# Two-sequence trunk with recurrent mixing, latent attention and gated feed-forward

A Trainium2 kernel in Tile, and a series of changes to it. Each change is traced through the code, then its result is given.

The kernel runs one trunk layer over two sequences of 512 rows: norm, projections, a recurrent mixer and softmax attention driven as interleaved Python generators, then an output projection and a gated feed-forward. Most matrix products split each operand into a high and a low F32R part and sum three TensorE products in PSUM. The feed-forward forms `gate_up(j)` for 22 column tiles by a seven-product block scheme: `a_blocks` yields weight quarters and their sums and differences, and `prod` multiplies them with the operands `B11` to `T4`. Weights arrive through `nc.sync.dma_start`, and ScalarE, VectorE and GpSimd prepare operands, while ScalarE and VectorE drain PSUM. Tiles come from tagged pools with a fixed number of slots; semaphores derived from each tile's reads and writes order the engines, and a slot passes on when all accessors of its tile are done.

## The inputs

The reference program's inputs, by name, type and shape:

~~~text
x_prompt: float32 [1, 512, 1024]
x_sample: float32 [1, 512, 1024]
norm_mix_g: float32 [1, 1024]
w_in: float32 [1, 1024, 4416]
shift_mu: float32 [1, 2, 1952]
decay_w2: float32 [1, 2, 64, 512]
decay_w0: float32 [1, 2, 512]
iclr_a2: float32 [1, 2, 64, 512]
iclr_a0: float32 [1, 2, 512]
gate_g2: float32 [1, 160, 512]
k_k: float32 [1, 512]
k_a: float32 [1, 512]
r_k: float32 [1, 8, 64]
gn_g: float32 [1, 512]
gn_b: float32 [1, 512]
w_oa: float32 [1, 512, 1024]
q_norm_g: float32 [1, 256]
w_uq: float32 [1, 256, 768]
kv_norm_g: float32 [1, 128]
w_ukv: float32 [1, 128, 1024]
w_ob: float32 [1, 512, 1024]
w_out: float32 [1, 1024, 1024]
norm_ffn_g: float32 [1, 1024]
w_gu: float32 [1, 1024, 5632]
w_down: float32 [1, 2816, 1024]
final_norm_g: float32 [1024]
~~~

## The kernel

This version passes the check below. Parts that the changes do not touch are left out, as marked.

~~~python
import math
from contextlib import ExitStack
import numpy as np
import concourse.bass as bass
import concourse.tile as tile
from concourse import mybir
from concourse._compat import with_exitstack
F32 = mybir.dt.float32
F32R = mybir.dt.float32r
AF = mybir.ActivationFunctionType
ALU = mybir.AluOpType
AX = mybir.AxisListType
PSUM = bass.MemoryType.PSUM
DRAM = bass.MemoryType.DRAM
P = 128
NB = 2
S = 512
D = 1024
KD = D // P
FF = 2816
NFF = FF // P
CH = 64
NCH = S // CH
NPAIR = 4
KAPPA = math.exp(-0.5)
RMS_EPS = 1e-6
GN_EPS = 64e-5
QSCALE = 96 ** -0.5
C_GMIX, C_GFFN, C_MU0, C_MU1, C_KK, C_KA, C_RK, C_GNG, C_GNB, C_W0, C_A0, C_QG, C_KVG = (
    0, 8, 16, 32, 48, 52, 56, 60, 64, 68, 76, 84, 86)
NCOL = 87
NF = 4
NST = 1
PSTAG = ("mg", 2)
ALAG = 2
NSTART = 27
L1, L2, L3 = 0.8, 0.7, 0.9
TL = 42
SLACK = 1.4
SLS = 1.4
PB = (4, 1)
PCE = lambda nc: nc.gpsimd
PRE = lambda nc: nc.vector
QLE = lambda nc: nc.vector
NT = 2
NBLK = 5
TCARGS = dict(schedule_with_timeline_sim=True)
LSPLIT = lambda nc: ((nc.gpsimd, 0, 16),)
T_W, T_A, T_G, T_X, T_R, T_K, T_V = 0, 1, 2, 3, 4, 8, 12
@with_exitstack
def trunk(ctx, tc, outs, x, w_in, w2, g2, w_uq, w_ukk, w_ukv, w_oab, w_out, w_gu, w_down,
          cols, fng, ident, te, to, mask2, reset, blk64, blk2):
    nc = tc.nc
    out_p, out_s = outs
    def pool(stack, name, bufs=1, **kw):
        return stack.enter_context(tc.tile_pool(name=name, bufs=bufs, reuse_waits="tile", **kw))
    def ppool(stack, name, bufs=1):
        return stack.enter_context(tc.tile_pool(name=name, bufs=bufs, space=PSUM, reuse_waits="tile"))
    pe = {"cost": 0.0, "now": 0.0, "pin": False}
    def pin(ins, cost):
        if pe["pin"]:
            tc.keep_in_program_order(ins)
        pe["cost"] += cost
    def mm(out, lhsT, rhs, start=True, stop=True, **kw):
        n = math.prod(rhs.shape[1:]) * (1 if rhs.dtype == F32R else 4) / 2400
        pin(nc.tensor.matmul(out, lhsT, rhs, start=start, stop=stop, **kw), n if out.shape[0] > 64 else n / 2)
    def tr4(ps, src):
        for t in range(4):
            pin(nc.tensor.transpose(ps[:, t * P:(t + 1) * P], src(t), idn), P / 1200)
    def split(hi, lo, src, eng=None):
        nc.scalar.copy(hi, src)
        (eng or nc.vector).tensor_sub(lo, src, hi)
    def mm3(out, whi, wlo, xhi, xlo, start=True, stop=True, **kw):
        mm(out, whi, xhi, start=start, stop=False, **kw)
        yield 0
        mm(out, whi, xlo, start=False, stop=False, **kw)
        yield 0
        mm(out, wlo, xhi, start=False, stop=stop, **kw)
        yield 0
    const = pool(ctx, "const")
    dram = pool(ctx, "dram", space=DRAM)
    col = const.tile([P, NCOL], F32, name="col")
    nc.sync.dma_start(col, cols)
    idn = const.tile([P, P], F32, name="idn")
    nc.sync.dma_start(idn, ident)
    def cc(i, n=1, rows=slice(0, P)):
        return col[rows, i:i + n]
    c0 = const.tile([P, 16], F32, name="c0")
    half = const.tile([P, 16], F32, name="half")
    oka = const.tile([P, 4], F32, name="oka")
# ... lines 91 to 94 left out
    ones = const.tile([P, 1], F32, name="ones")
    nc.gpsimd.memset(ones, 1.0)
    mhalf = const.tile([P, 16], F32, name="mhalf")
    nc.gpsimd.memset(mhalf, -0.5)
    rwkv_in = [[dram.tile([P, 8, S], F32, name=f"rwkv_in{b}{p}") for p in range(NPAIR)] for b in range(NB)]
    gate_d = [[dram.tile([P, 2, S], F32, name=f"gate_d{b}{j}") for j in range(KD)] for b in range(NB)]
    o_d = [[dram.tile([P, S], F32, name=f"o_d{b}{p}") for p in range(NPAIR)] for b in range(NB)]
    y_d = [[dram.tile([P, S], F32, name=f"y_d{b}{p}") for p in range(NPAIR)] for b in range(NB)]
    def rstd_cols(dst, ss, n, scale, eps):
        nc.vector.tensor_scalar(dst, ss, scale, eps, op0=ALU.mult, op1=ALU.add)
        nc.gpsimd.tensor_tensor(dst, dst, mhalf[:, :n], op=ALU.pow)
    def row_stats(pp, sq, nh, name):
        ps = pp.tile([P, 512], F32, tag="mg", name=f"ss_{name}")
        sel = blk2sb if nh == 2 else ones
        for t in range(4):
            mm(ps[:, t * nh:(t + 1) * nh], sq[:, t * P:(t + 1) * P], sel)
        return ps[:, :4 * nh]
    def bcast_rows(sp, pp, rn, nh, name, rbtag):
        rb = sp.tile([P, S], F32, tag=rbtag[0], bufs=rbtag[1], name=f"rb_{name}")
        rb = rb.rearrange("p (t h c) -> p t h c", t=4, h=nh)
        nc.scalar.copy(rb, rn.rearrange("p (t h) -> p t h", t=4).unsqueeze(3).to_broadcast([P, 4, nh, P // nh]))
        ps = pp.tile([P, 512], F32, tag="mg", name=f"rbp_{name}")
        tr4(ps, lambda t: rb[:, t].rearrange("p h c -> p (h c)"))
        return ps
    def drive(threads):
        threads = [[off, g, 0.0] for off, g in threads]
        pe["pin"] = True
        while threads:
# ... lines 123 to 133 left out
            try:
                with tc.high_priority(offset=run[0]):
                    r = next(run[1])
            except StopIteration:
# ... lines 138 to 146 left out
    cp = pool(ctx, "c2")
    msk = cp.tile([P, P], F32, name="msk")
    nc.sync.dma_start(msk, mask2)
    rst = cp.tile([P, S], F32, name="rst")
    nc.sync.dma_start(rst, reset)
    b64 = cp.tile([P, P], F32, name="b64")
    nc.sync.dma_start(b64, blk64)
    blk2sb = cp.tile([P, 2], F32, name="blk2sb")
    nc.sync.dma_start(blk2sb, blk2)
    front = ctx.enter_context(ExitStack())
    psf = ppool(front, "psf")
    def pf(name):
        return psf.tile([P, S], F32, tag="f", bufs=NF, name=name)
    def mg(name):
        return psf.tile([P, S], F32, tag="mg", bufs=2, name=name)
    class _MG:
        def tile(self, shape, dt, tag=None, name=None):
            return mg(name)
    class _PS:
        def tile(self, shape, dt, tag=None, name=None):
            return psf.tile([P, S], F32, tag=PSTAG[0], bufs=PSTAG[1], name=name)
    class _PF:
        def tile(self, shape, dt, tag=None, name=None):
            return pf(name)
    e_d = [dram.tile([32, CH, CH], F32, name=f"e_d{i}") for i in range(2)]
    nt_d = [dram.tile([32, CH, CH], F32, name=f"nt_d{i}") for i in range(2)]
    bo_d = [[dram.tile([P, S], F32, name=f"bo_d{b}{p}") for p in range(NPAIR)] for b in range(NB)]
    mla_d = [dram.tile([P, 3, S], F32, name=f"mla_d{b}") for b in range(NB)]
    kr_d = [dram.tile([64, S], F32, name=f"kr_d{b}") for b in range(NB)]
    done = set()
    solved = {}
    hst = ctx.enter_context(ExitStack())
    hp = pool(hst, "h", side="right")
    h_hi = [hp.tile([P, KD, S], F32R, name=f"h_hi{b}") for b in range(NB)]
    h_lo = [hp.tile([P, KD, S], F32R, name=f"h_lo{b}") for b in range(NB)]
    wp = pool(hst, "w1", side="right")
    def norm_T(t, xt, sp, newps, gcol, hi, lo, name):
        ss = sp.tile([P, 1], F32, tag="nss", bufs=4, name=f"nss_{name}{t}")
        ht = sp.tile([P, D], F32, tag="nh", bufs=2, name=f"nh_{name}{t}")
        nc.scalar.activation(ht, xt, AF.Square, accum_out=ss)
        rstd_cols(ss, ss, 1, 1.0 / D, RMS_EPS)
        nc.vector.tensor_scalar_mul(ht, xt, ss)
        ts = slice(t * P, (t + 1) * P)
        for g in range(2):
            ps = newps(f"nt_{name}{t}{g}")
            tr4(ps, lambda i: ht[:, (g * 4 + i) * P:(g * 4 + i + 1) * P])
            gs = slice(g * 4, (g + 1) * 4)
            sc = sp.tile([P, 4, P], F32, tag="nsc", bufs=2, name=f"nsc_{name}{t}{g}")
# ... lines 195 to 198 left out
    def proj(ti, name):
        res = [pf(f"pj_{name}{b}") for b in range(NB)]
        wt = []
        for q in range(2):
            raw = wp.tile([P, 4 * P], F32, tag="wraw", bufs=2, name=f"wraw_{name}{q}")
            nc.sync.dma_start(raw, w_in[ti][:, q * 512:(q + 1) * 512])
            hi = wp.tile([P, 4 * P], F32R, tag="whi", bufs=2, name=f"whi_{name}{q}")
            lo = wp.tile([P, 4 * P], F32R, tag="wlo", bufs=2, name=f"wlo_{name}{q}")
            split(hi, lo, raw)
            wt.append((hi, lo))
        for b in range(NB):
            for k in range(KD):
# ... lines 211 to 215 left out
    def sh(name):
        return wp.tile([P, S], F32, tag="sh", bufs=2, name=name)
    def shifted(out, ps, ti, rows=slice(0, P)):
        nc.scalar.activation(out[rows], ps[rows], AF.Copy, scale=c0[rows, ti:ti + 1])
        nc.vector.scalar_tensor_tensor(out=out[rows, 1:S], in0=ps[rows, 0:S - 1], scalar=cc(C_MU0 + ti, 1, rows),
                                       in1=out[rows, 1:S], op0=ALU.mult, op1=ALU.add)
        nc.vector.scalar_tensor_tensor(out=out[rows, 0:S - 1], in0=ps[rows, 1:S], scalar=cc(C_MU1 + ti, 1, rows),
                                       in1=out[rows, 0:S - 1], op0=ALU.mult, op1=ALU.add)
    def rkv_tiles(p):
        for i, ti in enumerate((T_R, T_K, T_V)):
            for b, ps in enumerate((yield from proj(7 + 3 * p + i, f"rkv{p}{i}"))):
                t = sh(f"shr{p}{i}{b}")
                shifted(t, ps, ti + p)
                nc.sync.dma_start(rwkv_in[b][p][:, i], t)
    def gate_tile(j, e):
        for b, ps in enumerate((yield from proj(19 + 2 * j + e, f"gt{j}{e}"))):
            t = sh(f"gtt{j}{e}{b}")
            nc.scalar.activation(t, ps, AF.Tanh, scale=0.5)
            nc.sync.dma_start(gate_d[b][j][:, e], t)
    def mla_tiles():
        for i in range(3):
            for b, ps in enumerate((yield from proj(i, f"mla{i}"))):
                t = sh(f"mla{i}{b}")
                nc.scalar.copy(t, ps)
                nc.sync.dma_start(mla_d[b][:, i], t)
    with ExitStack() as s0:
        xp = pool(s0, "xp")
        xts = []
        for b in range(NB):
            xt = []
            for t in range(4):
                xtile = xp.tile([P, D], F32, tag="x", bufs=8, name=f"x{b}{t}")
                (nc.sync, nc.scalar)[t % 2 if b == 0 else 0].dma_start(xtile, x[b, t * P:(t + 1) * P, :])
                xt.append(xtile)
            xts.append(xt)
        for b in range(NB):
            for t in range(4):
                norm_T(t, xts[b][t], xp, mg, C_GMIX, h_hi[b], h_lo[b], f"m{b}")
    def lora_phase():
        with ExitStack() as sl:
            lp = pool(sl, "lora")
            lw = [[lp.tile([P, S], F32R, name=f"lw{b}{i}") for i in range(2)] for b in range(NB)]
            la = [[lp.tile([P, S], F32R, name=f"la{b}{i}") for i in range(2)] for b in range(NB)]
            lg = [[lp.tile([P, S], F32R, name=f"lg{b}{i}") for i in range(2)] for b in range(NB)]
            lx = [[lp.tile([P, S], F32R, name=f"lx{b}{i}") for i in range(2)] for b in range(NB)]
            tosb = lp.tile([64, S], F32, name="tosb")
# ... lines 262 to 291 left out
            w2hi = lp.tile([P, 4, S], F32R, name="w2hi")
            w2lo = lp.tile([P, 4, S], F32R, name="w2lo")
            g2hi = lp.tile([P, 2, S], F32R, name="g2hi")
            g2lo = lp.tile([P, 2, S], F32R, name="g2lo")
            for i in range(4):
                t = lp.tile([P, S], F32, tag="raw", bufs=2, name=f"w2raw{i}")
                nc.sync.dma_start(t, w2[i])
                split(w2hi[:, i], w2lo[:, i], t)
            for i in range(2):
                t = lp.tile([P, S], F32, tag="raw", bufs=2, name=f"g2raw{i}")
                nc.sync.dma_start(t, g2[i])
                split(g2hi[:, i], g2lo[:, i], t)
            for p in range(NPAIR):
                for b in range(NB):
                    sl_p = slice(p * P, (p + 1) * P)
                    for i in range(4):
# ... lines 308 to 310 left out
                        t = lp.tile([P, S], F32, tag="lut", bufs=4, name=f"lut{b}{p}{i}")
# ... lines 312 to 320 left out
                    t = lp.tile([P, S], F32, tag="lut", bufs=4, name=f"lugt{b}{p}")
# ... lines 322 to 326 left out
    def attn_norms(ap, b):
        def nsq(nm):
            return ap.tile([P, S], F32, tag="nsq", bufs=1, name=nm)
        def normed(i0, n, gcol, dsts, nm):
            pq = ap.tile([P, n, S], F32, tag="pq", name=f"pq{nm}")
            nc.sync.dma_start(pq, mla_d[b][:, i0:i0 + n])
            rn = ap.tile([P, 8], F32, tag="rn", bufs=2, name=f"rn{nm}")
            for i in range(n):
                sq = nsq(f"sq{nm}{i}")
                nc.scalar.activation(sq, pq[:, i], AF.Square)
                yield 10 if i == 0 else 1.5
                ps = pf(f"ss_{nm}{i}")
                for t in range(4):
                    mm(ps[:, t:t + 1], sq[:, t * P:(t + 1) * P], ones)
                nc.scalar.copy(rn[:, i * 4:i * 4 + 4], ps[:, :4])
            if n == 2:
                nc.vector.tensor_add(rn[:, :4], rn[:, :4], rn[:, 4:])
            rstd_cols(rn[:, :4], rn[:, :4], 4, 1.0 / (n * P), RMS_EPS)
            yield 4
            rb = bcast_rows(ap, _PF(), rn[:, :4], 1, nm, ("qf", 1))
            for i in range(n):
                t = nsq(f"nf{nm}{i}")
                nc.vector.scalar_tensor_tensor(out=t, in0=pq[:, i], scalar=cc(gcol + i), in1=rb,
                                               op0=ALU.mult, op1=ALU.mult)
                split(*dsts[i], t)
            yield 1
        qn = [[ap.tile([P, S], F32R, tag=f"qn{i}{j}", name=f"qn{b}{i}{j}") for j in range(2)] for i in range(2)]
        yield from normed(0, 2, C_QG, qn, f"q{b}")
        kvn = [ap.tile([P, S], F32R, tag=f"kvn{j}", name=f"kvn{b}{j}") for j in range(2)]
        yield from normed(2, 1, C_KVG, [kvn], f"k{b}")
        return qn, kvn
    def attn_v(ap, b, kvn):
        wv = ap.tile([P, S], F32, tag="pr", bufs=ALAG + 1, name=f"wv{b}")
        nc.sync.dma_start(wv, w_ukv)
        wvh = ap.tile([P, S], F32R, tag="qh", bufs=2, name=f"wvh{b}")
        wvl = ap.tile([P, S], F32R, tag="ql", bufs=2, name=f"wvl{b}")
        split(wvh, wvl, wv)
        vt = ap.tile([P, 4, S], F32, tag="vt", name=f"vt{b}")
# ... lines 365 to 370 left out
        kr = ap.tile([64, S], F32, tag="pr", bufs=ALAG + 1, name=f"kr{b}")
        nc.sync.dma_start(kr, kr_d[b])
        kt = [[ap.tile([P, S], F32R, tag=f"kt{e}{j}", name=f"kt{b}{e}{j}") for j in range(2)] for e in range(2)]
# ... lines 374 to 378 left out
    def attn_k(ap, b, p, kvn):
        wk = ap.tile([P, P], F32, tag="wk", bufs=2, name=f"wk{b}{p}")
        nc.sync.dma_start(wk, w_ukk[p])
        wkh = ap.tile([P, P], F32R, tag="wkh", bufs=2, name=f"wkh{b}{p}")
        wkl = ap.tile([P, P], F32R, tag="wkl", bufs=2, name=f"wkl{b}{p}")
        split(wkh, wkl, wk)
        ps = pf(f"kps{b}{p}")
        yield from mm3(ps, wkh, wkl, kvn[0], kvn[1])
        return ps
    def attn_kt(kt, ps):
        for e in range(2):
            rows = slice(0, 64) if e == 0 else slice(64, 128)
            nc.scalar.copy(kt[e][0][rows], ps[rows])
            nc.vector.tensor_sub(kt[e][1][rows], ps[rows], kt[e][0][rows])
    def attn_q(ap, b, hd, qn, tab):
        wq = ap.tile([P, 2 * P], F32, tag="wq", bufs=2, name=f"wq{b}{hd}")
        nc.sync.dma_start(wq, w_uq[hd])
        wqh = ap.tile([P, 2 * P], F32R, tag="wqh", bufs=2, name=f"wqh{b}{hd}")
        wql = ap.tile([P, 2 * P], F32R, tag="wql", bufs=2, name=f"wql{b}{hd}")
# ... lines 398 to 402 left out
        qf = ap.tile([P, S], F32, tag="qf", bufs=1, name=f"qf{b}{hd}")
        nc.vector.tensor_mul(qf, ps, tab[hd % 2])
        qh = ap.tile([P, S], F32R, tag="qh", bufs=2, name=f"qh{b}{hd}")
        ql = ap.tile([P, S], F32R, tag="ql", bufs=2, name=f"ql{b}{hd}")
        split(qh, ql, qf, QLE(nc))
        return qh, ql, pe["now"] + pe["cost"] + 2.6
    def attention(ap, tab):
        pending = []
        def finish():
# ... lines 412 to 427 left out
            ob = ap.tile([P, S], F32, tag="pr", bufs=ALAG + 1, name=f"ob{b}{p}")
# ... lines 429 to 431 left out
        for b in range(NB):
# ... lines 433 to 437 left out
            for hd in range(8):
                qh, ql, at = q
                e = hd % 2
                if e == 0:
                    pT = [ap.tile([P, 4, S], F32, tag="pT", bufs=2, name=f"pT{b}{hd + i}") for i in range(2)]
                for qb in range(4):
# ... lines 444 to 447 left out
                    mx = ap.tile([P, 4], F32, tag="mx", bufs=4, name=f"mx{b}{hd}{qb}")
                    nc.vector.reduce_max(mx[:, 0:1], sc, axis=AX.X)
                    nc.vector.tensor_scalar_mul(mx[:, 1:2], mx[:, 0:1], -QSCALE)
                    pr = ap.tile([P, S], F32, tag="pr", bufs=ALAG + 1, name=f"pr{b}{hd}{qb}")
                    nc.scalar.activation(pr, sc, AF.Exp, scale=QSCALE, bias=mx[:, 1:2], accum_out=mx[:, 2:3])
                    nc.vector.reciprocal(mx[:, 3:4], mx[:, 2:3])
                    PRE(nc).tensor_scalar(pr, pr, mx[:, 3:4], 0.0, op0=ALU.mult, op1=ALU.add)
                    pending.append((b, hd, qb, pr, pT, vt, pe["now"] + 3))
                    if hd * 4 + qb >= NSTART and nxt is not None:
                        try:
# ... lines 458 to 472 left out
            if nxt is not None:
                norms = yield from nxt
    rst_ = ctx.enter_context(ExitStack())
    rp = pool(rst_, "rp")
    zf = rp.tile([P, S], F32, tag="tmp", bufs=NT, name="zf")
    nc.gpsimd.memset(zf, 0.0)
    zr = rp.tile([P, P], mybir.dt.bfloat16, tag="zr", name="zr")
# ... lines 480 to 483 left out
    NI = 2
    HA, HB = slice(0, 64), slice(64, 128)
    Q = [slice(i * 32, i * 32 + 32) for i in range(4)]
    def tr_halves(name, src, dsts):
        ps = mg(name)
        tr4(ps, lambda t: src[:, t * P:(t + 1) * P])
        for dst, h in dsts:
            d2 = dst.rearrange("p (t o) k -> p o t k", o=2)
            for o in range(2):
                nc.scalar.copy(d2[:, o], ps[o * 64:(o + 1) * 64].rearrange("p (t c) -> p t c", t=4)[:, :, h * 64:(h + 1) * 64])
    class Unit:
        count = 0
        def __init__(self, b, p):
            self.b, self.p, self.nm = b, p, f"{b}{p}"
            self.par = Unit.count % 2
            Unit.count += 1
        def tmp(self, name):
            return rp.tile([P, S], F32, tag="tmp", bufs=NT, name=f"{name}{self.nm}")
        def prep(self, free):
            b, p, nm, tmp = self.b, self.p, self.nm, self.tmp
            kra, krb, arb, bka, bkb = [], [], [], [], []
            x3 = rp.tile([P, 3, S], F32, tag="rkv", bufs=1, name=f"rkv{nm}")
# ... lines 506 to 514 left out
            rn = rp.tile([P, 8], F32, tag="rn", bufs=2, name=f"rn{nm}")
# ... lines 516 to 519 left out
            nkk = rp.tile([P, S], F32, tag="nkk", bufs=1, name=f"nkk{nm}")
# ... lines 521 to 523 left out
            bp = mg(f"bp{nm}")
            mm(bp, b64, bo)
            yield 1
            nc.vector.tensor_mul(bo, bp, v_)
            nc.sync.dma_start(bo_d[b][p], bo)
            halves = []
            for d in range(NI):
                def rev(t):
                    return t[:, ::-1] if d else t
                c_ = tmp(f"c{d}")
                nc.sync.dma_start(c_, rwkv_in[b][p][:, 3 + d])
                a_ = rp.tile([P, S], F32, tag="a", bufs=1, name=f"a{nm}{d}")
                nc.sync.dma_start(a_, rwkv_in[b][p][:, 5 + d])
                nc.vector.tensor_tensor_scan(c_, rst, c_, 0.0, op0=ALU.mult, op1=ALU.add)
                pp_ = rp.tile([P, NCH, CH + 1], F32, tag="pp", bufs=2, name=f"pp{nm}{d}")
                nc.gpsimd.memset(pp_[:, :, 0:1], 1.0)
                nc.scalar.activation(pp_[:, :, 1:], c_.rearrange("p (c t) -> p c t", c=NCH), AF.Exp)
                nc.scalar.activation(c_, c_, AF.Exp, scale=-1.0)
                bt_ = rp.tile([P, S], F32, tag="bt", bufs=2, name=f"bt{nm}{d}")
                nc.vector.scalar_tensor_tensor(out=bt_, in0=rev(nkk), scalar=-1.0, in1=a_, op0=ALU.mult, op1=ALU.mult)
                nc.vector.tensor_mul(bt_, bt_, c_)
                kt_ = rp.tile([P, S], F32, tag="kt", bufs=2, name=f"kt{nm}{d}")
                nc.scalar.activation(kt_, a_, AF.Identity, scale=cc(C_KA + p), bias=oka[:, p:p + 1])
                nc.vector.tensor_mul(kt_, kt_, rev(k_))
                nc.vector.tensor_mul(kt_, kt_, c_)
                halves.append((rev, pp_, bt_, kt_))
            yield free
            sva = rp.tile([P, NI, NCH, CH], F32, tag="sva", bufs=2, name=f"sva{nm}")
            svb = rp.tile([P, NI, NCH, CH], F32, tag="svb", bufs=2, name=f"svb{nm}")
            pc = rp.tile([P, NI, NCH], F32, tag="pc", bufs=2, name=f"pc{nm}")
            nc.gpsimd.memset(sva[HA, :, 0, :], 0.0)
            nc.gpsimd.memset(svb[HB, :, 0, :], 0.0)
            mb = msk.unsqueeze(1).to_broadcast([P, 4, P])
            for d, (rev, pp_, bt_, kt_) in enumerate(halves):
                ka_ = rp.tile([P, NCH, P], F32, tag="kra", bufs=4, name=f"kra{nm}{d}")
                kb_ = rp.tile([P, NCH, P], F32, tag="krb", bufs=4, name=f"krb{nm}{d}")
# ... lines 560 to 564 left out
                nt_ = rp.tile([P, NCH, CH], F32, tag="nt", bufs=1, name=f"nt{nm}{d}")
                rb_ = rp.tile([P, NCH, CH], F32, tag="arb", bufs=4, name=f"arb{nm}{d}")
# ... lines 567 to 580 left out
                nc.gpsimd.tensor_scalar(pc[:, d], pp_[:, :, CH], 1.0, 0.0, op0=ALU.mult, op1=ALU.add)
                kra.append(ka_), krb.append(kb_), arb.append(rb_)
            self.lanes()
            for d, (rev, pp_, bt_, kt_) in enumerate(halves):
# ... lines 585 to 596 left out
                ba_ = rp.tile([P, NCH, CH], F32, tag="bka", bufs=4, name=f"bka{nm}{d}")
                bb_ = rp.tile([P, NCH, CH], F32, tag="bkb", bufs=4, name=f"bkb{nm}{d}")
                for t_ in (bt_, kt_):
                    t3 = t_.rearrange("p (c t) -> p c t", c=NCH)
                    PCE(nc).tensor_mul(t3, t3, pc[:, d].unsqueeze(2).to_broadcast([P, NCH, CH]))
                vv = v_
                if d:
# ... lines 604 to 611 left out
                yield 0.5
                bka.append(ba_), bkb.append(bb_)
            self.sva, self.svb, self.pc = sva, svb, pc
            self.kra, self.krb, self.arb, self.bka, self.bkb = kra, krb, arb, bka, bkb
        def lanes(self):
            nm = self.nm
            nt, ed = nt_d[self.par], e_d[self.par]
            lane = rp.tile([P, 32, 32], F32, tag="lane", bufs=1, name=f"lane{nm}")
# ... lines 620 to 624 left out
            for eng, m0, m1 in LSPLIT(nc):
                el = rp.tile([P, m1 - m0, 32], F32, tag=f"el{m0}", bufs=1, name=f"el{nm}{m0}")
# ... lines 627 to 631 left out
            for s in range(31):
                n = 31 - s
                for eng, m0, m1, el in els:
# ... lines 635 to 637 left out
                    lt = rp.tile([P, 144], F32, tag=f"lt{m0}", bufs=1, name=f"lt{nm}{s}{m0}")
# ... lines 639 to 650 left out
        def merge(self):
# ... lines 652 to 654 left out
            for i in range(NI):
                e_ = rp.tile([P, NCH, CH], F32, tag="e", bufs=4, name=f"e{nm}{i}")
                def tmp3(name):
                    return rp.tile([P, NCH, 32], F32, tag=name, bufs=1, name=f"{name}{nm}{i}")
# ... lines 659 to 680 left out
        def state(self):
            nm, sva, svb, pc, ee = self.nm, self.sva, self.svb, self.pc, self.ee
            kra, krb, arb, bka, bkb = self.kra, self.krb, self.arb, self.bka, self.bkb
            op = psf.tile([P, S], F32, tag="o", bufs=1, name=f"o{nm}")
# ... lines 685 to 687 left out
            for c in range(NCH):
                s1 = psf.tile([P, NI, CH], F32, tag="st", bufs=NST, name=f"s1{nm}{c}")
# ... lines 690 to 692 left out
                rs_ = rp.tile([P, NI, CH], F32, tag="rs", bufs=3, name=f"rs{nm}{c}")
                nc.vector.tensor_copy(rs_, s1)
                def oslice(i):
                    cn = c if i == 0 else NCH - 1 - c
                    return slice(cn * CH, (cn + 1) * CH)
                def orev(i, t):
                    return t if i == 0 else t[:, ::-1]
# ... lines 700 to 706 left out
                if not last:
                    sp_ = rp.tile([P, NI, CH], F32, tag="rs", bufs=3, name=f"sp{nm}{c}")
# ... lines 709 to 711 left out
                s2 = psf.tile([P, NI, CH], F32, tag="st", bufs=NST, name=f"s2{nm}{c}")
# ... lines 713 to 718 left out
                if not last:
                    s3 = psf.tile([P, NI, CH], F32, tag="st", bufs=NST, name=f"s3{nm}{c}")
# ... lines 721 to 731 left out
        def post(self):
            b, p, nm = self.b, self.p, self.nm
            def tmp(name):
                return rp.tile([P, S], F32, tag="pt", bufs=1, name=f"{name}{nm}")
            os_ = rp.tile([P, S], F32, tag="os", bufs=1, name=f"os{nm}")
            nc.scalar.copy(os_, self.op)
            yield 1
            mp = psf.tile([P, S], F32, tag=PSTAG[0], bufs=PSTAG[1], name=f"mp{nm}")
            mm(mp, b64, os_)
            yield 2
            nc.vector.scalar_tensor_tensor(out=os_, in0=mp, scalar=-1.0 / CH, in1=os_, op0=ALU.mult, op1=ALU.add)
# ... lines 743 to 746 left out
            rn = rp.tile([P, 8], F32, tag="rnp", bufs=2, name=f"gnr{nm}")
# ... lines 748 to 754 left out
    NU = len(units)
    def has(*k):
        return lambda: k in done
    def state_thread():
        for i in range(NU):
            yield has("merge", i)
            yield has("prep", i)
            yield 1
            yield from units[i].state()
            done.add(("state", i))
    def post_thread():
        for i in range(NU):
            yield has("state", i)
            yield from units[i].post()
            done.add(("post", i))
    def prep_thread():
        for i, (_, p) in enumerate(order):
            yield has("rkv", p)
            yield from units[i].prep(has("state", i - 2) if i > 1 else 0)
            done.add(("prep", i))
    def merge_thread():
        for i in range(NU):
            yield has("lanes", units[i].nm)
            yield "at", solved[units[i].nm]
            yield from units[i].merge()
            done.add(("merge", i))
    def fill_thread():
# ... lines 782 to 789 left out
        with ExitStack() as sa:
            ap = pool(sa, "attn", side="right")
            tab = []
            for e, src in enumerate((te, to)):
                t = ap.tile([P, S], F32, name=f"tab{e}")
                nc.sync.dma_start(t, src)
                tab.append(t)
            yield from attention(ap, tab)
        fwr.append(pool(ctx, "fwr", side="right"))
        mtiles(sw, 1, side="right")
        wop.append(pool(sw, "wo", side="right"))
        wq.append(wo_quarter(0, 0))
    def combine(b, cp_, newps, m):
        yo = [[cp_.tile([P, NPAIR, S], F32R, name=f"yo{b}{e}{j}") for j in range(2)] for e in range(2)]
        for e in (1, 0):
            for p in range(NPAIR):
                t = cp_.tile([P, S], F32, tag="ld", bufs=2, name=f"ld{b}{e}{p}")
                nc.sync.dma_start(t, (y_d, o_d)[e][b][p])
                if e == 0:
                    bg = cp_.tile([P, 2, S], F32, tag="g3", bufs=2, name=f"bg{b}{p}")
# ... lines 810 to 815 left out
        for j in range(KD):
            g_ = cp_.tile([P, 2, S], F32, tag="g3", bufs=2, name=f"g3{j}{b}")
            nc.sync.dma_start(g_, gate_d[b][j])
            for e in (1, 0):
                raw = cp_.tile([P, 4 * P], F32, tag="raw", bufs=2, name=f"wab{b}{j}{e}")
                nc.sync.dma_start(raw, w_oab[j][:, e * 512:(e + 1) * 512])
                wt = [cp_.tile([P, 4 * P], F32R, tag=f"w{i}", bufs=2, name=f"wab{b}{j}{e}{i}") for i in range(2)]
# ... lines 823 to 832 left out
            nc.vector.scalar_tensor_tensor(out=m[1][:, j], in0=g_[:, 0], scalar=0.5, in1=m[0][:, j],
                                           op0=ALU.mult, op1=ALU.subtract)
    p4 = ctx.enter_context(ExitStack())
    x2 = []
    mt = [None, None]
    m0st = ExitStack()
    def mtiles(st, b, **kw):
        mp_ = pool(st, f"m{b}", **kw)
        mt[b] = [mp_.tile([P, KD, S], F32R, name=f"m{b}{j}") for j in range(2)]
    sw = ExitStack()
    wop, wq, fwr = [], [], []
    def wo_quarter(b, q):
        hi = wop[0].tile([P, KD, 256], F32R, tag="woh", bufs=2, name=f"woh{b}{q}")
        lo = wop[0].tile([P, KD, 256], F32R, tag="wol", bufs=2, name=f"wol{b}{q}")
        for k2 in range(KD // 2):
            ks = slice(k2 * 2, k2 * 2 + 2)
            raw = wop[0].tile([P, 2, 256], F32, tag="raw", bufs=2, name=f"wor{b}{q}{k2}")
            nc.sync.dma_start(raw, w_out[ks, :, q * 256:(q + 1) * 256].rearrange("k p c -> p k c"))
            split(hi[:, ks], lo[:, ks], raw)
        return hi, lo
    def combine_thread():
        for i in range(NU):
            yield has("post", i)
        yield has("attn", 0)
        rst_.close()
        x2p = pool(p4, "x2p")
        x2.extend(x2p.tile([P, D], F32, name=f"x2_{t}") for t in range(8))
        for t in range(8):
            nc.sync.dma_start(x2[t], x[t // 4, (t % 4) * P:(t % 4 + 1) * P, :])
        mtiles(m0st, 0)
        with ExitStack() as s3:
            yield from combine(0, pool(s3, "c30"), mg, mt[0])
    done.add(("rkv", 0))
    drive([(200000, state_thread()), (150000, post_thread()), (120000, merge_thread()),
           (100000, prep_thread()), (0, fill_thread()), (0, combine_thread())])
    front.close()
    ps4 = ppool(p4, "ps4")
    BANKS = ("b0", "b1", "b2", "b3")
    rot = [0]
    def dn(name):
        rot[0] += 1
        return ps4.tile([P, 512], F32, tag=BANKS[rot[0] % 4], bufs=2, name=name)
    def run(gen):
        for _ in gen:
            pass
    def mm3x(*a, **kw):
        run(mm3(*a, **kw))
    def project(b, q, ws, ts_=range(4)):
        for t in ts_:
            ts = slice(t * P, (t + 1) * P)
            ps = dn(f"pwo{b}{t}{q}")[:, 0:256]
            for k in range(KD):
                mm3x(ps, mt[b][0][:, k, ts], mt[b][1][:, k, ts], ws[0][:, k], ws[1][:, k],
                     start=(k == 0), stop=(k == KD - 1))
            xv = x2[b * 4 + t][:, q * 256:(q + 1) * 256]
            nc.vector.tensor_add(xv, xv, ps)
    for q in range(4):
        project(0, q, wq.pop() if wq else wo_quarter(0, q))
    m0st.close()
    with ExitStack() as s3:
        run(combine(1, pool(s3, "c31", side="right"), dn, mt[1]))
        wq.append(wo_quarter(1, 0))
    KH = KD // 2
    def operand(pl, name):
        return [pl.tile([P, KH, S], F32R, name=f"{name}{i}") for i in range(2)]
    bst = ExitStack()
    bp_ = pool(bst, "bp")
    B11, B21, B22, T1 = (operand(bp_, n) for n in ("B11", "B21", "B22", "T1"))
    nst = ExitStack()
    np_ = pool(nst, "np4")
    def normed(b, t):
        xt, name = x2[b * 4 + t], f"{b}{t}"
        ss = np_.tile([P, 1], F32, tag="nss", bufs=4, name=f"nssf{name}")
        ht = np_.tile([P, D], F32, tag="nh", bufs=1, name=f"nhf{name}")
        nc.scalar.activation(ht, xt, AF.Square, accum_out=ss)
        rstd_cols(ss, ss, 1, 1.0 / D, RMS_EPS)
        nc.vector.tensor_scalar_mul(ht, xt, ss)
        res = []
        for g in range(2):
            ps = dn(f"nt_f{name}{g}")
            tr4(ps, lambda i: ht[:, (g * 4 + i) * P:(g * 4 + i + 1) * P])
            sc = np_.tile([P, KH, P], F32, tag=f"nsc{g}", bufs=(4, 2)[g], name=f"nscf{name}{g}")
            nc.vector.tensor_mul(sc, ps.rearrange("p (k t) -> p k t", k=KH),
                                 cc(C_GFFN + g * KH, KH).unsqueeze(2).to_broadcast([P, KH, P]))
            res.append(sc)
        return res
    def first_norm(t):
        ts = slice(t * P, (t + 1) * P)
        for dst, sc in zip((B11, B21), normed(0, t)):
            split(dst[0][:, :, ts], dst[1][:, :, ts], sc, nc.gpsimd)
    def combo(dst, t, src, eng):
        ts = slice(t * P, (t + 1) * P)
        split(dst[0][:, :, ts], dst[1][:, :, ts], src, eng)
    def second_norm(t):
        ts = slice(t * P, (t + 1) * P)
        b12, b22 = normed(1, t)
        combo(B22, t, b22, nc.gpsimd)
        t1 = np_.tile([P, KH, P], F32, tag="nt", bufs=2, name=f"ntf{t}")
        nc.vector.tensor_sub(t1, b12, B11[0][:, :, ts])
        nc.vector.tensor_sub(t1, t1, B11[1][:, :, ts])
        combo(T1, t, t1, nc.gpsimd)
        nc.gpsimd.tensor_sub(b12, b22, b12)
        return b12
    def other_combos(t, t3):
        ts = slice(t * P, (t + 1) * P)
        combo(T3, t, t3, nc.vector)
        nc.vector.tensor_add(t3, t3, B11[0][:, :, ts])
        nc.vector.tensor_add(t3, t3, B11[1][:, :, ts])
        combo(T2, t, t3, nc.vector)
        nc.gpsimd.tensor_sub(t3, B21[0][:, :, ts], t3)
        nc.gpsimd.tensor_add(t3, t3, B21[1][:, :, ts])
        combo(T4, t, t3, nc.gpsimd)
    def fw_raw(src, name):
        raw = fwr[0].tile([P, D], F32, tag="raw", bufs=3, name=name)
        nc.sync.dma_start(raw, src)
        return raw
    def block(src, name):
        hi = fw.tile([P, 512], F32R, tag="bhi", bufs=NBLK, name=f"{name}h")
        lo = fw.tile([P, 512], F32R, tag="blo", bufs=NBLK, name=f"{name}l")
        split(hi, lo, src)
        return hi, lo
    def a_blocks(j):
        g = fw_raw(w_gu[j, 0], f"graw{j}")
        a11, a12 = g[:, :512], g[:, 512:]
        def tmp(i):
            return fw.tile([P, 512], F32, tag="s", bufs=3, name=f"s{i}_{j}")
        yield block(a11, f"a11_{j}")
        if j < 2:
            yield block(a12, f"a12_{j}")
        u = fw_raw(w_gu[j, 1], f"uraw{j}")
        a21, a22 = u[:, :512], u[:, 512:]
        s1, s2 = tmp(1), tmp(2)
        nc.gpsimd.tensor_add(s1, a21, a22)
        nc.gpsimd.tensor_sub(s2, s1, a11)
        yield block(s1, f"S1_{j}")
        yield block(s2, f"S2_{j}")
        if j > 1:
            yield block(a12, f"a12_{j}")
        s4 = tmp(4)
        nc.gpsimd.tensor_sub(s4, a12, s2)
        yield block(s4, f"S4_{j}")
        s3 = tmp(3)
        nc.gpsimd.tensor_sub(s3, a11, a21)
        yield block(s3, f"S3_{j}")
        yield block(a22, f"a22_{j}")
    a_d = [dram.tile([P, NB, S], F32, name=f"a_d{j}") for j in range(NFF)]
    def prod(ps, wt, op_, first):
        for k in range(KH):
            mm3x(ps, wt[0][:, k * P:(k + 1) * P], wt[1][:, k * P:(k + 1) * P], op_[0][:, k], op_[1][:, k],
                 start=(first and k == 0), stop=False, skip_group_check=True)
    ev = {}
    def bank(i, name):
        return ps4.tile([P, S], F32, tag=BANKS[i], bufs=2, name=name)
    def gate_up(j):
        blk = a_blocks(j)
        c11 = bank(0, f"pgA{j}")
        prod(c11, next(blk), B11, True)
        p1 = ev["p"].tile([P, S], F32, tag="p1", bufs=2, name=f"p1_{j}")
        nc.scalar.copy(p1, c11)
        yield
        def left():
            prod(c11, next(blk), B21, False)
            a = ev["p"].tile([P, NB, S], F32, tag="a", bufs=2, name=f"a{j}")
            nc.scalar.activation(a[:, 0], c11, AF.Silu)
            return a
        if j < 2:
            a = left()
            yield
        y = bank(1, f"pgB{j}")
        prod(y, next(blk), T1, True)
        p5 = ev["p"].tile([P, S], F32, tag="p5", bufs=2, name=f"p5_{j}")
        nc.scalar.copy(p5, y)
        yield
        x_ = bank(2, f"pgC{j}")
        prod(x_, next(blk), T2, True)
        e1 = ev["p"].tile([P, S], F32, tag="e1", bufs=1, name=f"e1_{j}")
# ... lines 1009 to 1022 left out
        yield
        prod(x_, wt, T4, False)
        nc.vector.tensor_add(p1, p1, x_)
        nc.vector.tensor_mul(a[:, 0], a[:, 0], p1)
# ... lines 1027 to 1033 left out
    wo1 = [wo_quarter(1, q) for q in (2, 3)]
    t3 = []
    for t in range(4):
        for q in (2, 3):
            project(1, q, wo1[q - 2], [t])
        if t:
            t3.append(second_norm(t - 1))
    sw.close()
    fw = pool(ctx, "fw", side="right")
    tp_ = ctx.enter_context(ExitStack())
    tpp = pool(tp_, "tpp", side="right")
    T2, T3, T4 = (operand(tpp, n) for n in ("T2", "T3", "T4"))
    for t in range(3):
        other_combos(t, t3[t])
    st = [gate_up(j) for j in range(NFF)]
    evst = ExitStack()
    class _EV:
        def tile(self, *a, **kw):
            if "q" not in ev:
                nst.close()
                ev["q"] = pool(evst, "evp")
            return ev["q"].tile(*a, **kw)
    ev["p"] = _EV()
    t3.append(second_norm(3))
    other_combos(3, t3[3])
    for i in range(2):
        for j in range(2):
# ... lines 1061 to 1069 left out
    bst.close()
    fp = pool(p4, "fp")
    groups = [[0]] + [[g, g + 1] for g in range(1, NFF - 3, 2)] + [[NFF - 3, NFF - 2, NFF - 1]]
    fg = None
    for gi, grp in enumerate(groups):
        acts, wds = [], []
        for j in grp:
            pieces = []
            for nm, src in (("a", a_d[j].rearrange("p b s -> p (b s)")), ("d", w_down[j])):
                if gi == 0:
                    raw = fw_raw(src, f"{nm}raw{j}")
                    pieces.append([block(raw[:, i * 512:(i + 1) * 512], f"{nm}{j}{i}") for i in range(2)])
                else:
                    raw = fp.tile([P, D], F32, tag="raw", bufs=3, name=f"{nm}raw{j}")
                    nc.sync.dma_start(raw, src)
                    hi = fp.tile([P, 2, 512], F32R, tag=f"{nm}hi", bufs=4, name=f"{nm}hi{j}")
                    lo = fp.tile([P, 2, 512], F32R, tag=f"{nm}lo", bufs=4, name=f"{nm}lo{j}")
                    r2 = raw.rearrange("p (i c) -> p i c", i=2)
                    split(hi, lo, r2)
                    pieces.append([(hi[:, i], lo[:, i]) for i in range(2)])
            acts.append(pieces[0]), wds.append(pieces[1])
        if gi == 1:
            fg = fp.tile([P, D], F32, name="fg")
            nc.sync.dma_start(fg, fng)
        lastg = gi == len(groups) - 1
        for tt in range(8):
            b, t = tt // 4, tt % 4
            ts = slice(t * P, (t + 1) * P)
            for hf in range(2):
                ps = dn(f"pdn{gi}{tt}{hf}")
                for n in range(len(grp)):
                    mm3x(ps, acts[n][b][0][:, ts], acts[n][b][1][:, ts], *wds[n][hf],
# ... lines 1102 to 1104 left out
            if lastg:
                ss = fp.tile([P, 1], F32, tag="fss", bufs=2, name=f"fss{tt}")
                junk = fp.tile([P, D], F32, tag="fj", bufs=1, name=f"fj{tt}")
# ... lines 1108 to 1111 left out
def layout(i):
# ... lines 1113 to 1117 left out
    A = 2048
    kr = 4384 + np.arange(32)
    rot = np.concatenate([kr[16:], kr[:16]])
    cols = [4000 + np.arange(128), 4128 + np.arange(128), 4256 + np.arange(128), None,
            3584 + np.arange(128), 3712 + np.arange(128), 3840 + np.arange(128)]
    for p in range(4):
        for o in (0, 512, 1024):
            cols.append(A + o + p * 128 + np.arange(128))
    for j in range(8):
        cols.append(j * 128 + np.arange(128))
        cols.append(1024 + j * 128 + np.arange(128))
    wt = np.zeros((len(cols), P, KD, P), f)
    for t, c in enumerate(cols):
        if c is None:
            c = np.concatenate([kr, rot, 3968 + np.arange(32)])
        wt[t, :, :, :len(c)] = w[:, c].reshape(KD, P, len(c)).transpose(1, 0, 2)
    r["w_in"] = wt.reshape(len(cols), P, KD * P)
# ... lines 1135 to 1153 left out
    r["w_out"] = a["w_out"][0].reshape(KD, P, D)
    gu = a["w_gu"][0].reshape(KD, P, 2, NFF, P)
    r["w_gu"] = gu.transpose(3, 2, 1, 0, 4).reshape(NFF, 2, P, KD * P)
    r["w_down"] = a["w_down"][0].reshape(NFF, P, D)
    cl = np.zeros((P, NCOL), f)
    def put(c, v):
        v = v.reshape(-1, P).T
        cl[:, c:c + v.shape[1]] = v
# ... lines 1162 to 1194 left out
    m2 = np.concatenate([s[:, None] < s[None], s[:, None] <= s[None]], 1).astype(f)
    r["mask2"] = np.concatenate([m2, m2])
    rs = np.ones((P, S), f)
    rs[:, ::CH] = 0
    r["reset"] = rs
    b2 = np.zeros((P, 2), f)
    b2[:64, 0] = 1
    b2[64:, 1] = 1
    r["blk2"] = b2
    r["blk64"] = np.kron(np.eye(2, dtype=f), np.ones((64, 64), f))
    return {k: np.ascontiguousarray(v) for k, v in r.items()}
def kernel(**inputs):
# ... lines 1207 to 1210 left out
    for k, v in layout(inputs).items():
        arrays[f"in_{k}"] = v
        args[k] = nc.dram_tensor(f"in_{k}", v.shape, mybir.dt.from_np(v.dtype), kind="ExternalInput").ap()
    outs = [nc.dram_tensor(f"out_{i}", (S, D), F32, kind="ExternalOutput").ap() for i in range(NB)]
    with tile.TileContext(nc, **TCARGS) as tc:
        trunk(tc, outs, **args)
    res = run_bass_kernel_spmd(nc, [arrays], core_ids=[0]).results[0]
    return tuple(res[f"out_{i}"].reshape(1, S, D) for i in range(NB))
~~~

## The check

Each version is built for the chip and then run in the instruction-level simulator with its race detector on. The run must end, and the outputs must be finite and agree with the reference within bounds. A version can fail by a data race (a PSUM bank conflict among them), a semaphore race, a deadlock, NaN or inf, wrong values, a read of memory that it has not written, or a refusal by the build. The simulator fills memory that was never written with NaN and refuses most reads of bytes that still belong to an earlier tile. Tile gives a tile its slot at its first write; tiles of one tag take their slots in the order in which the code first writes them, while other ready work may be reordered; a deadlock over slots is found when the kernel is built.

## Change 1, to the kernel above

~~~diff
--- before.py
+++ after.py
@@ -952,8 +952,8 @@
         split(hi, lo, src)
         return hi, lo
     def a_blocks(j):
-        g = fw_raw(w_gu[j, 0], f"graw{j}")
-        a11, a12 = g[:, :512], g[:, 512:]
+        g, u = fw_raw(w_gu[j, 0], f"graw{j}"), fw_raw(w_gu[j, 1], f"uraw{j}")
+        a11, a12, a21, a22 = g[:, :512], g[:, 512:], u[:, :512], u[:, 512:]
         def tmp(i):
             return fw.tile([P, 512], F32, tag="s", bufs=3, name=f"s{i}_{j}")
         yield block(a11, f"a11_{j}")
~~~

The change makes `a_blocks` load both `graw{j}` and `uraw{j}` at its start, while the later line that loads `uraw{j}` and rebinds `a21, a22` stays in place. Two things are to be checked: whether the three `raw` slots of `fwr` can serve every load in written order while `gate_up(0)` and `gate_up(1)` interleave, and whether `s1` and `s3` read `a21` from a loaded tile.

`fw_raw` takes a tile of tag `raw` with `bufs=3` and fills it by `nc.sync.dma_start`. Each `j` now takes `graw{j}`, an early `uraw{j}`, and a late `uraw{j}` at the unchanged line. No instruction reads the early tile, since `a21, a22` are rebound first. Its only accessor is its own DMA, so its slot is free once that load ends.

With the two generators in turn, the written order is `graw0`, early `uraw0`, `graw1`, early `uraw1`, late `uraw0`. The first three fill the three slots. Early `uraw1` takes the slot that early `uraw0` left, and late `uraw0` takes it next. The tiles that stay held are then `graw0`, `graw1` and one late `uraw`, three in three slots, and late `uraw1` waits for the same holders as in the kernel above, which passes. The early tiles hold nothing against later loads.

`nc.gpsimd.tensor_add(s1, a21, a22)` and `nc.gpsimd.tensor_sub(s3, a11, a21)` stand after the rebinding. Both read views of the late tile, filled from `w_gu[j, 1]`, and the tracked write orders them behind that DMA. `s1` and `s3` therefore read loaded data.

Verdict: it passes the check.

Result: the version passed the check.

## Change 2, to the kernel above

~~~diff
--- before.py
+++ after.py
@@ -868,10 +868,12 @@
     front.close()
     ps4 = ppool(p4, "ps4")
     BANKS = ("b0", "b1", "b2", "b3")
-    rot = [0]
+    rot, nbank = [0], [3]
     def dn(name):
         rot[0] += 1
-        return ps4.tile([P, 512], F32, tag=BANKS[rot[0] % 4], bufs=2, name=name)
+        return ps4.tile([P, 512], F32, tag=BANKS[rot[0] % nbank[0]], bufs=2, name=name)
+    def bank(i, name):
+        return ps4.tile([P, S], F32, tag=BANKS[i], bufs=2, name=name)
     def run(gen):
         for _ in gen:
             pass
~~~

The change lets `dn` rotate over the first `nbank[0]`, here three, of the four `BANKS` tags and adds an earlier definition of `bank`. Two things are to be checked: whether each `dn` tile on `b0` to `b2` gets a slot without waiting on work behind it, and whether `bank` in `gate_up` still yields tiles that no pending `dn` tile blocks.

`dn` takes tags `b0`, `b1`, `b2` in turn, each with `bufs=2`, so six slots serve its tiles, and among `dn` tiles one waits at most for the one six calls earlier. In `project` a tile is filled by eight `mm3x` calls and read by the very next `nc.vector.tensor_add(xv, xv, ps)`. In `normed` it is filled by `tr4` and read by the next `tensor_mul`. These readers are written before the following `dn` call. `combine` receives its PSUM tiles as `newps`; its first call is given `mg`, one tag with `bufs=2`, so six slots are ample for the second. The down projection rebinds `ps` at each `dn` call, so the reader of each tile, in a line left out, also stands before the next call. Every earlier tile is drained by work ahead of the waiting one.

The earlier `bank` and the one above `gate_up` have the same body, and the later definition rebinds the name. Four tags of two [P, 512] F32 tiles are eight tiles of 2 KiB, the eight banks in the Trainium skill's page "PSUM — Partial Sum Buffer". The last `dn` tiles before the products are those of `second_norm(3)`, each read by its own `tensor_mul`. No `dn` tile stays pending when `bank(0, ...)`, `bank(1, ...)` and `bank(2, ...)` are taken.

Verdict: it passes the check.

Result: the version passed the check.

## Change 3, on top of change 2

~~~diff
--- before.py
+++ after.py
@@ -144,15 +144,6 @@
                 r = r * (SLS if run[0] == 200000 else SLACK) + pe["now"]
             run[2] = r
         pe["pin"] = False
-    cp = pool(ctx, "c2")
-    msk = cp.tile([P, P], F32, name="msk")
-    nc.sync.dma_start(msk, mask2)
-    rst = cp.tile([P, S], F32, name="rst")
-    nc.sync.dma_start(rst, reset)
-    b64 = cp.tile([P, P], F32, name="b64")
-    nc.sync.dma_start(b64, blk64)
-    blk2sb = cp.tile([P, 2], F32, name="blk2sb")
-    nc.sync.dma_start(blk2sb, blk2)
     front = ctx.enter_context(ExitStack())
     psf = ppool(front, "psf")
     def pf(name):
@@ -474,6 +465,14 @@
                 norms = yield from nxt
     rst_ = ctx.enter_context(ExitStack())
     rp = pool(rst_, "rp")
+    msk = rp.tile([P, P], F32, name="msk")
+    nc.sync.dma_start(msk, mask2)
+    rst = rp.tile([P, S], F32, name="rst")
+    nc.sync.dma_start(rst, reset)
+    b64 = rp.tile([P, P], F32, name="b64")
+    nc.sync.dma_start(b64, blk64)
+    blk2sb = rp.tile([P, 2], F32, name="blk2sb")
+    nc.sync.dma_start(blk2sb, blk2)
     zf = rp.tile([P, S], F32, tag="tmp", bufs=NT, name="zf")
     nc.gpsimd.memset(zf, 0.0)
     zr = rp.tile([P, P], mybir.dt.bfloat16, tag="zr", name="zr")
@@ -905,13 +904,13 @@
     def normed(b, t):
         xt, name = x2[b * 4 + t], f"{b}{t}"
         ss = np_.tile([P, 1], F32, tag="nss", bufs=4, name=f"nssf{name}")
-        ht = np_.tile([P, D], F32, tag="nh", bufs=1, name=f"nhf{name}")
+        ht = np_.tile([P, D], F32, tag="nh", bufs=2, name=f"nhf{name}")
         nc.scalar.activation(ht, xt, AF.Square, accum_out=ss)
         rstd_cols(ss, ss, 1, 1.0 / D, RMS_EPS)
         nc.vector.tensor_scalar_mul(ht, xt, ss)
         res = []
         for g in range(2):
-            ps = dn(f"nt_f{name}{g}")
+            ps = bank(3, f"nt_f{name}{g}")
             tr4(ps, lambda i: ht[:, (g * 4 + i) * P:(g * 4 + i + 1) * P])
             sc = np_.tile([P, KH, P], F32, tag=f"nsc{g}", bufs=(4, 2)[g], name=f"nscf{name}{g}")
             nc.vector.tensor_mul(sc, ps.rearrange("p (k t) -> p k t", k=KH),
@@ -943,7 +942,7 @@
         combo(T2, t, t3, nc.vector)
         nc.gpsimd.tensor_sub(t3, B21[0][:, :, ts], t3)
         nc.gpsimd.tensor_add(t3, t3, B21[1][:, :, ts])
-        combo(T4, t, t3, nc.gpsimd)
+        combo(T4, t, t3, nc.vector)
     def fw_raw(src, name):
         raw = fwr[0].tile([P, D], F32, tag="raw", bufs=3, name=name)
         nc.sync.dma_start(raw, src)
@@ -966,6 +965,8 @@
         s1, s2 = tmp(1), tmp(2)
         nc.gpsimd.tensor_add(s1, a21, a22)
         nc.gpsimd.tensor_sub(s2, s1, a11)
+        if j < 2:
+            yield block(a12, f"a12_{j}")
         yield block(s1, f"S1_{j}")
         yield block(s2, f"S2_{j}")
         if j > 1:
@@ -1039,7 +1040,8 @@
         for q in (2, 3):
             project(1, q, wo1[q - 2], [t])
         if t:
-            t3.append(second_norm(t - 1))
+            with tc.high_priority(offset=3000):
+                t3.append(second_norm(t - 1))
     sw.close()
     fw = pool(ctx, "fw", side="right")
     tp_ = ctx.enter_context(ExitStack())
@@ -1056,7 +1058,8 @@
                 ev["q"] = pool(evst, "evp")
             return ev["q"].tile(*a, **kw)
     ev["p"] = _EV()
-    t3.append(second_norm(3))
+    with tc.high_priority(offset=3000):
+        t3.append(second_norm(3))
     other_combos(3, t3[3])
     for i in range(2):
         for j in range(2):
@@ -1071,6 +1074,7 @@
     evst.close()
     bst.close()
     fp = pool(p4, "fp")
+    nbank[0] = 4
     groups = [[0]] + [[g, g + 1] for g in range(1, NFF - 3, 2)] + [[NFF - 3, NFF - 2, NFF - 1]]
     fg = None
     for gi, grp in enumerate(groups):
~~~

The change moves four constants into `rp`, puts the norm transposes on `bank(3, ...)`, doubles `nh`, raises the second norms' priority, moves a `T4` subtraction to `nc.vector`, restores four-way `dn` rotation late, and adds a yield in `a_blocks`. Two things are to be checked: whether all uses of `msk`, `rst`, `b64` and `blk2sb` precede `rst_.close()`, and whether `a_blocks` yields in the order `gate_up` consumes.

The printed uses of `msk`, `rst` and `b64` stand in `Unit.prep` and `Unit.post`, and `row_stats` names `blk2sb` as a matmul operand. `combine_thread` yields `has("post", i)` for every `i` below `NU` before `rst_.close()`, and each `post` follows its unit's `prep` and `state`. As far as the printed lines show, the four constants are used inside the life of `rp`.

In `a_blocks`, the version it starts from already yields `block(a12, f"a12_{j}")` for `j < 2` right after `a11`. That line remains, and a second such yield now stands after `s2`. For `j` of 0 and 1 the sequence becomes a11, a12, a12, S1, S2, S4, S3, a22: eight blocks.

`gate_up` takes a11 for `c11` and the first a12 in `left()`. `prod(y, next(blk), T1, True)` then receives a12 where S1 belongs, and `prod(x_, next(blk), T2, True)` receives S1 where S2 belongs. `p5` copies the wrong product, and `x_` is added into `p1`, which multiplies `a[:, 0]`. The shapes agree, so nothing stops the run. Two of the 22 feed-forward tiles are wrong, and the down projection sums them into the outputs.

Verdict: it gives wrong values.

Result: the version gave wrong values.

~~~text
output 0 (1, 512, 1024): relative error 5.407e-01 (under 2e-2 is asked for); farthest at (0, 154, 193): -70.66441345214844 for -9.359282493591309
output 1 (1, 512, 1024): relative error 1.015e+00 (under 2e-2 is asked for); farthest at (0, 5, 228): 76.98001861572266 for -32.784820556640625
~~~

## Change 4, on top of change 1

~~~diff
--- before.py
+++ after.py
@@ -957,13 +957,11 @@
         def tmp(i):
             return fw.tile([P, 512], F32, tag="s", bufs=3, name=f"s{i}_{j}")
         yield block(a11, f"a11_{j}")
-        if j < 2:
-            yield block(a12, f"a12_{j}")
-        u = fw_raw(w_gu[j, 1], f"uraw{j}")
-        a21, a22 = u[:, :512], u[:, 512:]
         s1, s2 = tmp(1), tmp(2)
         nc.gpsimd.tensor_add(s1, a21, a22)
         nc.gpsimd.tensor_sub(s2, s1, a11)
+        if j < 2:
+            yield block(a12, f"a12_{j}")
         yield block(s1, f"S1_{j}")
         yield block(s2, f"S2_{j}")
         if j > 1:
~~~

The change removes the second load of `uraw{j}` from `a_blocks` and, for `j < 2`, yields the `a12` block after `s1` and `s2` are computed. Two things are to be checked: whether the three-slot tags `raw` and `s` can be granted in written order across the interleaved `gate_up(0)` and `gate_up(1)`, and whether each `next(blk)` receives the block its `prod` call needs.

Tag `raw` has three slots, and each `a_blocks(j)` takes `graw{j}` and `uraw{j}` before its first yield. The loops `for i in range(2):` and `for j in range(2):` take both generators through a11, then both through a12. The `raw` order is `graw0`, `uraw0`, `graw1`, `uraw1`: four tiles, and the first three fill the slots. `s1` and `s2` are now written before the a12 yield, so the order on tag `s` is s1 and s2 of `j` 0, s1 and s2 of `j` 1, then s4 and s3 of `j` 0.

`uraw1` waits for one of three holders. `graw0` and `uraw0` are both still to be read by `nc.gpsimd.tensor_sub(s3, a11, a21)` of `j` 0. That s3 stands behind s1 of `j` 1 on its tag, and s1 of `j` 1 is the sum of the halves of `uraw1`. `graw1` is still to be read by s2 of `j` 1, which also reads that s1. Every holder waits on `uraw1`, and the circle is closed.

The yields keep the order a11, a12, S1, S2, S4, S3, a22 for `j < 2`, which suits `gate_up`. The build cannot place `uraw1`.

Verdict: it deadlocks.

Result: the version deadlocked.

~~~text
DeadlockException: Deadlock detected!
Tile uraw1_12949 (needed by I-12950, InstDMACopy from kernel.py::947) is waiting for a slot of tag 'raw' of pool 'fwr' (bufs=3); all of that tag's slots are held by graw0_12920, graw1_12947, uraw0_12922.
If the tiles on a line above must be live at the same time, raise bufs= for their tag or give some of them another tag.
  line 1213, in kernel: with tile.TileContext(nc, **TCARGS) as tc:
~~~
